# A change to a kernel

A Trainium2 kernel in raw Bass. Each change is traced through the code before it is run; then its result is given, and at the end why.

## The inputs

From the reference program:

~~~python
D_MODEL = 1024
BATCH = 1
SEQ = 256
DEPTH = 1
DEC_BATCH = 8
DEC_SEQ = 4
PAST_LEN = 2048
PAGE_SIZE = 128
HEAD_DIM = 64
D_MIX = D_MODEL
N_HEADS_A = 6
N_HEADS_B = 6
N_GROUPS_C = 4
D_A = N_HEADS_A * HEAD_DIM
D_B = N_HEADS_B * HEAD_DIM
D_C = D_MIX - D_A - D_B
C_GROUP = D_C // N_GROUPS_C
POOL_WINDOWS = (2, 4, 8, 16)
POOL_BUF = max(POOL_WINDOWS) - 1
CONV_A = 3
CONV_B = 31
D_IN = 3 * D_A + 2 * D_B + D_C
IN_SPLITS = (D_A, 2 * D_A, 3 * D_A, 3 * D_A + D_B, 3 * D_A + 2 * D_B)
N_EXPERTS = 64
TOP_K = 8
N_EXPERT_GROUPS = 8
TOPK_GROUPS = 4
D_EXPERT = 256
D_SHARED = 256
ROUTED_SCALE = 2.5
N_MOD = 6
EPS = 1e-6
kernel_name = 'hybrid_conv_pool_moe_adaln_decode_step'
_drawn_inputs = setup_inputs
def setup_inputs(seed: int = 0) -> dict:
    key = jax.random.key(seed)
    ks = iter(jax.random.split(key, 40))
    def nrm(shape, s):
        return jax.random.normal(next(ks), shape, jnp.float32) * s
    L = DEPTH
    return {
        'x_prompt': nrm((BATCH, SEQ, D_MODEL), 1.0),
        'x_sample': nrm((DEC_BATCH, DEC_SEQ, D_MODEL), 1.0),
        'c_prompt': nrm((BATCH, D_MODEL), 1.0),
        'c_sample': nrm((DEC_BATCH, D_MODEL), 1.0),
        'state_conv_a': nrm((L, DEC_BATCH, CONV_A - 1, D_A), 1.0),
        'state_conv_b': nrm((L, DEC_BATCH, CONV_B - 1, D_B), 1.0),
        'state_pool': nrm((L, DEC_BATCH, POOL_BUF, D_C), 1.0),
        'w_ada': nrm((L, D_MODEL, N_MOD * D_MODEL), 0.5 * D_MODEL ** -0.5),
        'b_ada': nrm((L, N_MOD * D_MODEL), 0.02),
        'norm_mix_g': 1.0 + nrm((L, D_MODEL), 0.02),
        'w_in': nrm((L, D_MODEL, D_IN), D_MODEL ** -0.5),
        'conv_a_w': nrm((L, CONV_A, D_A), CONV_A ** -0.5),
        'conv_b_w': nrm((L, CONV_B, D_B), CONV_B ** -0.5),
        'conv_b_bias': nrm((L, D_B), 0.02),
        'ln_b_g': 1.0 + nrm((L, D_B), 0.02),
        'ln_b_b': nrm((L, D_B), 0.02),
        'pool_w': nrm((L, N_GROUPS_C, C_GROUP, C_GROUP), C_GROUP ** -0.5),
        'pool_scale': 1.0 + nrm((L, D_C), 0.1),
        'w_out': nrm((L, D_MIX, D_MODEL), D_MIX ** -0.5),
        'norm_ffn_g': 1.0 + nrm((L, D_MODEL), 0.02),
        'w_router': nrm((L, D_MODEL, N_EXPERTS), D_MODEL ** -0.5),
        'router_bias': nrm((L, N_EXPERTS), 0.01),
        'w_gate': nrm((L, N_EXPERTS, D_MODEL, D_EXPERT), D_MODEL ** -0.5),
        'w_up': nrm((L, N_EXPERTS, D_MODEL, D_EXPERT), D_MODEL ** -0.5),
        'w_down': nrm((L, N_EXPERTS, D_EXPERT, D_MODEL), D_EXPERT ** -0.5),
        'ws_gate': nrm((L, D_MODEL, D_SHARED), D_MODEL ** -0.5),
        'ws_up': nrm((L, D_MODEL, D_SHARED), D_MODEL ** -0.5),
        'ws_down': nrm((L, D_SHARED, D_MODEL), D_SHARED ** -0.5),
        'final_norm_g': 1.0 + nrm((D_MODEL,), 0.02),
    }
def setup_inputs(seed=0):
    import zlib
    import numpy as np
    out = dict(_drawn_inputs(seed))
    spreads = {}
    factors = {'conv_b_bias': 3.368,
     'ln_b_g': 31.863,
     'ln_b_b': 27.723,
     'final_norm_g': 20.378,
     'pool_scale': 5.577,
     'norm_ffn_g': 3.841,
     'router_bias': 2.67}
    for name, (base, spread) in spreads.items():
        noise = np.random.default_rng([zlib.crc32(name.encode()), seed]).standard_normal(out[name].shape)
        drawn = base * np.exp(spread * noise) if base else spread * noise
        out[name] = __import__('jax').numpy.asarray(drawn.astype(out[name].dtype))
    for name, factor in factors.items():
        out[name] = (out[name] * factor).astype(out[name].dtype)
    return out
~~~

## The kernel

This version passes the check below. Parts that the changes do not touch are left out, as marked.

~~~python
from contextlib import ExitStack
import concourse.bass as bass
from concourse import mybir
F32 = mybir.dt.float32
F32R = mybir.dt.float32r
ALU = mybir.AluOpType
ACT = mybir.ActivationFunctionType
AX_X = mybir.AxisListType.X
P = 128
D = 1024
C = D // P
SEQ, NSEQ, STEPS = 256, 8, 4
NS = NSEQ * STEPS
T = SEQ + NS
TT = 96
NT = T // TT
# ... lines 17 to 23 left out
E, F = 64, 256
GROUPS, TOPG = 8, 4
FC = F // P
# ... lines 27 to 29 left out
CAP = 64
MAXQ = E + T * 8 // CAP
NQ = MAXQ + 4
N_SEQ_ALL = NSEQ + 1
class Jobs:
    def __init__(self):
        self.names, self.bank, self.reader = [], {}, {}
    def add(self, name, bank, reader):
        self.names.append(name)
        self.bank[name], self.reader[name] = bank, reader
    def full(self, name):
# ... lines 41 to 44 left out
    def before(self, name):
# ... lines 46 to 98 left out
def layer(nc, x_prompt, x_sample, c_prompt, c_sample, state_a, state_b, state_p, w_ada, b_ada, norm_mix_g,
          w_in, conv_a_w, conv_b_w, conv_b_bias, ln_b_g, ln_b_b, pool_w, pool_scale, w_out, norm_ffn_g,
          w_router, router_bias, w_gate, w_up, w_down, ws_gate, ws_up, ws_down, final_norm_g,
          y_prompt, y_sample, na_p, nb_p, np_p, na_s, nb_s, np_s):
    J = plan_jobs()
    with ExitStack() as ctx:
        ctx.enter_context(nc.allow_non_contiguous_dma(reason="small vectors and state rows"))
        base = (nc.sbuf_base + 63) // 64 * 64
        def at(kb, name, shape, dt=F32):
            size = 4
            for k in shape[1:]:
                size *= k
            assert base + int(kb * 1024) + size <= nc.sbuf_top, name
            return nc.alloc_sbuf_tensor_at(name, shape, dt, offset=base + int(kb * 1024))
        def sem(name):
            return ctx.enter_context(nc.semaphore(name))
        gu_hi = at(0, "gu_hi", [P, 2, C, 2 * F], F32R)
        gu_lo = at(32, "gu_lo", [P, 2, C, 2 * F], F32R)
# ... lines 117 to 123 stand in the diff
        xT = at(161, "xT", [P, C, T])
        h_hi = at(170, "h_hi", [P, C, T], F32R)
        h_lo = at(179, "h_lo", [P, C, T], F32R)
        hid = at(188, "hid", [P, FC, T])
        hid_hi = at(190.25, "hid_hi", [P, FC, T], F32R)
# ... lines 129 to 141 stand in the diff
        w_out_sb = at(113, "w_out_sb", [P, C, D])
        cat = at(152, "cat", [P, C, T])
# ... lines 144 to 162 left out
        ident = at(196.5, "ident", [P, P])
        ones = at(197, "ones", [P, P])
        rstd = at(197.5, "rstd", [P, T])
        smallv = at(198.75, "smallv", [P, 3, C])
# ... lines 167 to 177 stand in the diff
        pw = at(204.5, "pw", [P, CC, P])
        invc = at(205.5, "invc", [P, CC, KP])
        cT = at(205.625, "cT", [P, C, N_SEQ_ALL])
        iota_i = at(206, "iota_i", [P, KP], mybir.dt.int32)
# ... lines 182 to 187 left out
        c_tok = at(88, "c_tok", [N_SEQ_ALL, D])
        c_sil = at(92, "c_sil", [N_SEQ_ALL, D])
        new_rows = at(170, "new_rows", [NS, 6, DA])
        w_rt = at(188, "w_rt", [P, C, E])
        bias_rt = at(190.25, "bias_rt", [TT, E])
        score = at(199, "score", [TT, NT, E])
        sel = at(199.75, "sel", [TT, NT, E])
        biased = at(203.375, "biased", [TT, NT, E])
        rt_a = at(204.125, "rt_a", [TT, NT, E])
        pair = at(204.875, "pair", [TT, NT * GROUPS, GROUPS])
# ... lines 198 to 202 left out
        before = at(207.375, "before", [TT, TT])
        cum = at(203.375, "cum", [P, E])
        tq_a = at(203.625, "tq_a", [P, E])
        tq_b = at(203.875, "tq_b", [P, E])
# ... lines 207 to 213 stand in the diff
        gu_ps = ctx.enter_context(nc.psum_tensor("gu_ps", [P, 4, 512], F32))
        bank4 = ctx.enter_context(nc.psum_tensor("bank4", [P, 512], F32))
        y_ps = ctx.enter_context(nc.psum_tensor("y_ps", [P, 2 * 512], F32))
        bank7 = ctx.enter_context(nc.psum_tensor("bank7", [P, 512], F32))
        bank = [gu_ps[:, i, :] for i in range(4)] + [bank4[:, :], y_ps[:, 0:512], y_ps[:, 512:], bank7[:, :]]
        def tile(name):
            return bank[J.bank[name]]
# ... lines 221 to 231 left out
        pads, pw_z = sem("pads"), sem("pw_z")
# ... lines 233 to 243 left out
        ln_mean, ln_sq_ready = sem("ln_mean"), sem("ln_sq_ready")
        cat_a, cat_b = sem("cat_a"), sem("cat_b")
# ... lines 246 to 259 stand in the diff
        mid_full = sem("mid_full")
        scat_done, gvec_done = sem("scat_done"), sem("gvec_done")
# ... lines 262 to 264 left out
        y_hi_done, y_lo_done = sem("y_hi_done"), sem("y_lo_done")
        down_full = sem("down_full")
# ... lines 267 to 272 stand in the diff
        def load_flag(eng, row, q):
            return eng.value_load(tab[0:1, row, bass.ds(q, 1)], min_val=0, max_val=E - 1)
        block = ctx.enter_context(nc.Block())
        @block.sync
        def _(sp):
            sp.dma_start(c_tok[0:1, :], c_prompt).then_inc(c_in, 16)
            sp.dma_start(c_tok[1:N_SEQ_ALL, :], c_sample).then_inc(c_in, 16)
            xs = x_sample.rearrange("b t d -> (b t) d")
            sp.dma_start(x_tok[:, 0, :], x_prompt[0, 0:TT, :]).then_inc(x_in, 16)
            sp.dma_start(x_tok[:, 1, :], x_prompt[0, TT:2 * TT, :]).then_inc(x_in, 16)
            sp.dma_start(x_tok[0:SEQ - 2 * TT, 2, :], x_prompt[0, 2 * TT:SEQ, :]).then_inc(x_in, 16)
            sp.dma_start(x_tok[SEQ - 2 * TT:TT, 2, :], xs).then_inc(x_in, 16)
            def load_ada(order, group):
                slot = order % 2
                sp.dma_start(ada[slot][:, :, :],
                             w_ada[0, :, group * D:(group + 1) * D].rearrange("(c p) n -> p c n", p=P)
                             ).then_inc(ada_in[slot], 16)
            load_ada(1, 1)
            sp.wait_ge(psum_full, J.full("hist_p"))
            load_ada(0, 0)
            w_in_v = w_in[0].rearrange("(c p) n -> p c n", p=P)
            for i, (a, b) in enumerate(((3 * DA, 3 * DA + 2 * DB), (0, 3 * DA), (3 * DA + 2 * DB, 3 * DA + 2 * DB + DC))):
                sp.dma_start(w_in_sb[:, :, a:b], w_in_v[:, :, a:b]).then_inc(win_in[i], 16)
            sp.wait_ge(psum_full, J.full("mod1"))
            load_ada(1, 2)
            sp.wait_ge(psum_full, J.full("mod0"))
            load_ada(0, 3)
            sp.wait_ge(psum_full, J.full("mod2"))
            load_ada(1, 4)
            sp.wait_ge(psum_full, J.full("mod3"))
            load_ada(0, 5)
            sp.wait_ge(psum_full, J.full("mod4"))
# ... lines 305 to 332 stand in the diff
            sp.dma_start(yp[TT:2 * TT, :], y_tok[:, 1, :]).then_inc(y_out, 16)
            sp.dma_start(yp[2 * TT:SEQ, :], y_tok[0:SEQ - 2 * TT, 2, :]).then_inc(y_out, 16)
            sp.dma_start(ys, y_tok[SEQ - 2 * TT:TT, 2, :]).then_inc(y_out, 16)
            sp.wait_ge(y_out, 64)
            sp.wait_ge(state_out, 16 * (5 + 3 * NSEQ))
        @block.gpsimd
        def _(pool):
            nc.gpsimd.memset(ident[:, :], 0.0).then_inc(ident_z, 1)
            nc.gpsimd.memset(ones[:, :], 1.0).then_inc(consts, 1)
            pool.wait_ge(ident_z, 1)
            nc.gpsimd.affine_select(out=ident[:, :], in_=ident[:, :], compare_op=ALU.not_equal, fill=1.0, base=0,
                                    pattern=[[-1, P]], channel_multiplier=1).then_inc(consts, 1)
            nc.gpsimd.memset(fold[:, :], 0.0).then_inc(ident_z, 1)
            nc.gpsimd.memset(before[:, :], 1.0).then_inc(ident_z, 1)
            pool.wait_ge(ident_z, 3)
            for i in range(2):
                nc.gpsimd.affine_select(out=fold[:, :], in_=fold[:, :], compare_op=ALU.not_equal, fill=1.0,
                                        base=-i * CAP, pattern=[[-1, CAP]], channel_multiplier=1).then_inc(ident_z, 1)
# ... lines 351 to 357 stand in the diff
            nc.gpsimd.memset(pc[:, :, 0:SP], 0.0).then_inc(pads, 1)
            nc.gpsimd.memset(pw[:, :, :], 0.0).then_inc(pw_z, 1)
            nc.gpsimd.iota(iota_i[:, :], pattern=[[1, KP]], base=1, channel_multiplier=0).then_inc(pads, 1)
            nc.gpsimd.memset(lower[:, :, :], 1.0).then_inc(lowmask, 1)
            pool.wait_ge(lowmask, 1)
            nc.gpsimd.affine_select(out=lower[:, :, :], in_=lower[:, :, :], compare_op=ALU.is_ge, fill=0.0, base=-1,
                                    pattern=[[1, GROUPS], [-1, GROUPS]], channel_multiplier=0).then_inc(lowmask, 1)
            for i, v in enumerate((norm_mix_g[0], norm_ffn_g[0], final_norm_g)):
# ... lines 366 to 380 left out
            pool.wait_ge(pads, 6)
# ... lines 382 to 403 left out
            for buf, first, chunks, start, hist in ((ua, 0, CA, WA, SA), (ub, CA, CB, WB, SB), (pc, CA + CB, CC, WP, SP)):
                nc.gpsimd.tensor_copy(steps[:, first:first + chunks, :].rearrange("p m (b l) -> p m b l", b=NSEQ),
# ... lines 406 to 416 left out
            pool.wait_ge(psum_full, J.full("ln_var"))
            pool.dma_start(w_rt[:, :, :], w_router[0].rearrange("(c p) n -> p c n", p=P)).then_inc(router_in, 16)
            pool.dma_start(bias_rt[:, :], router_bias.broadcast_to([TT, E])).then_inc(router_in, 16)
            def gu_low2(n, slot):
# ... lines 421 to 444 stand in the diff
        def modulate_prompt(act, h, i, shift):
            act.wait_ge(xn_ready[i], 1)
# ... lines 447 to 450 left out
        def _(act):
            act.dma_start(rows[0:KB, :], conv_b_w[0]).then_inc(rows_in, 16)
            act.dma_start(rows[KB:KB + KA, :], conv_a_w[0]).then_inc(rows_in, 16)
            for i, v in enumerate((conv_b_bias, ln_b_g, ln_b_b)):
# ... lines 455 to 464 left out
            def ready(name):
                act.wait_ge(psum_full, J.full(name))
                return tile(name)
            for c in range(C):
                nc.scalar.activation(xT[:, c, :], ready(f"x{c}")[:, 0:T], ACT.Copy).then_inc(act_read, 1)
# ... lines 470 to 476 left out
            for m in range(CA):
                nc.scalar.activation(cat[:, CA + m, :], ready(f"xa{m}")[:, 0:T], ACT.Copy).then_inc(act_read, 1)
                ps = ready(f"ca{m}")
                nc.scalar.activation(ua[:, m, SA:WA], ps[:, 0:SEQ], ACT.Copy)
                nc.scalar.activation(ua[:, m, WA:].rearrange("p (b l) -> p b l", b=NSEQ)[:, :, SA:],
                                     ps[:, SEQ:T].rearrange("p (b l) -> p b l", b=NSEQ), ACT.Copy).then_inc(act_read, 1)
                nc.scalar.activation(ba[:, m, :], ready(f"ba{m}")[:, 0:T], ACT.Copy).then_inc(act_read, 1)
            for m in range(CC):
                ps = ready(f"pc{m}")
                nc.scalar.activation(pc[:, m, SP:WP], ps[:, 0:SEQ], ACT.Copy)
                nc.scalar.activation(pc[:, m, WP:].rearrange("p (b l) -> p b l", b=NSEQ)[:, :, SP:],
                                     ps[:, SEQ:T].rearrange("p (b l) -> p b l", b=NSEQ), ACT.Copy).then_inc(act_read, 1)
            for i, (name, rows_n, cols) in enumerate((("new_a_prompt", SA, DA), ("new_a_sample", NS, DA),
                                                      ("new_b_prompt", SB, DB), ("new_b_sample", NS, DB),
                                                      ("new_p_prompt", SP, DC), ("new_p_sample", NS, DC))):
                nc.scalar.activation(new_rows[0:rows_n, i, 0:cols], ready(name)[0:rows_n, 0:cols],
                                     ACT.Copy).then_inc(act_read, 1)
            act.wait_ge(dve_read, J.read("ln_var"))
            nc.scalar.activation(rstd[:, :], rstd[:, :], ACT.Sqrt).then_inc(ln_rt, 1)
            act.wait_ge(lnn, 1)
            act.wait_ge(ua_done, 2 * CA)
# ... lines 498 to 504 stand in the diff
            act.wait_ge(h_sample[1], 1)
            act.wait_ge(h_prompt[1], C)
            act.wait_ge(state_out, 16 * (5 + 3 * NSEQ))
            nc.scalar.activation(h_hi[:, :, :], hT[:, :, :], ACT.Copy).then_inc(h_hi_ready, 1)
            ps = ready("router")
            nc.scalar.activation(score[:, :, :], ps[0:TT, 0:NT * E].rearrange("p (a e) -> p a e", a=NT),
                                 ACT.Sigmoid).then_inc(act_read, 1)
# ... lines 512 to 532 stand in the diff
                    act.wait_ge(y_full, q)
                    act.wait_ge(gvec_done, q)
                    nc.scalar.activation(y_hi[:, :], y_ps[:, :], ACT.Copy, scale=gvec[:, 1 - s:2 - s])\
                        .then_inc(y_hi_done, 1)
                act.wait_ge(mid_full, q + 1)
                nc.scalar.activation(silg[:, :, :], bank[1][:, 0:FC * CAP].rearrange("p (f j) -> p f j", f=FC),
                                     ACT.Silu).then_inc(silg_done, 1)
# ... lines 540 to 572 stand in the diff
                act.wait_ge(yt_full, k + 1)
                nc.scalar.activation(y_tok[:, k // 2, (k % 2) * 512:(k % 2) * 512 + 512], bank[1 + k][0:TT, :],
                                     ACT.Copy).then_inc(y_copied, 1)
        def add_down(q):
            nc.vector.wait_ge(acc_added, q * C + C)
            for c in range(C):
                nc.vector.wait_ge(down_full, q * C + c + 1)
                nc.vector.tensor_tensor(acc[:, c, :], bank[5 + c % 3][:, 0:T], acc[:, c, :], ALU.add)\
                    .then_inc(acc_added, 1)
            nc.vector.wait_ge(acc_added, q * C + 2 * C)
        @block.vector
        def _(dve):
            steps = [0]
            def chain(ins):
                steps[0] += 1
                ins.then_inc(vstep, 1)
                dve.wait_ge(vstep, steps[0])
            def ready(name):
                dve.wait_ge(psum_full, J.full(name))
# ... lines 592 to 594 left out
            dve.wait_ge(pads, 6)
            chain(nc.vector.tensor_copy(place[:, :], place_i[:, :]))
# ... lines 597 to 632 left out
            def rms(h, i, name, shift):
# ... lines 634 to 641 left out
                nc.vector.tensor_tensor(sample(h), sample(h), mod[:, shift, :, 1:].unsqueeze(3)
                                        .broadcast_to([P, C, NSEQ, STEPS]), ALU.add).then_inc(h_sample[i], 1)
# ... lines 644 to 703 left out
            dve.wait_ge(psum_full, J.full("new_b_sample"))
# ... lines 705 to 710 left out
            nc.vector.tensor_tensor(gu_lo[:, 0, 0:CV, :], raw_gu(0)[:, 0:CV, :], gu_hi[:, 0, 0:CV, :].bitcast(F32),
                                    ALU.subtract).then_inc(gu_lo_done, 1)
# ... lines 713 to 727 left out
            for k in range(2 * NT):
                dve.wait_ge(tok_hi_ready, k + 1)
                cols = slice((k % 2) * 512, (k % 2) * 512 + 512)
                nc.vector.tensor_tensor(tok_lo[:, k // 2, cols], ready(f"ht{k}")[0:TT, :],
                                        tok_hi[:, k // 2, cols].bitcast(F32), ALU.subtract).then_inc(dve_read, 1)
# ... lines 733 to 774 left out
            chain(nc.vector.scalar_tensor_tensor(gates[:, :, :], biased[:, :, :], SCALE,
                                                 gsum[:, 1, :].unsqueeze(2).broadcast_to([TT, NT, E]), ALU.mult,
                                                 ALU.mult))
# ... lines 778 to 784 stand in the diff
                .then_inc(sh_lo, 1)
            ps = ready("rank")
            nc.vector.scalar_tensor_tensor(rankm[:, :, :], ps[0:TT, 0:NT * E].rearrange("p (a e) -> p a e", a=NT), 1.0,
                                           sel[:, :, :], ALU.add, ALU.mult)
            nc.vector.tensor_copy(tq_a[:, :], ps[:, NT * E:NT * E + E]).then_inc(dve_read, 1)
            dve.wait_ge(dve_read, J.read("rank"))
            chain(nc.vector.tensor_scalar(rankm[:, :, :], rankm[:, :, :], -1.0, None, ALU.add))
            chain(nc.vector.tensor_scalar(tq_b[:, :], tq_a[:, :], float(CAP), 1.0, ALU.is_gt, ALU.add))
            for k in range(2, (T - 1) // CAP + 1):
                chain(nc.vector.scalar_tensor_tensor(tq_b[:, :], tq_a[:, :], float(k * CAP), tq_b[:, :], ALU.is_gt,
# ... lines 795 to 811 left out
            chain(nc.vector.tensor_scalar(col[:, 5:6], col[:, 0:1], float(E - 2), None, ALU.is_lt))
            chain(nc.vector.tensor_tensor(col[:, 2:3], col[:, 2:3], col[:, 5:6], ALU.mult))
            chain(nc.vector.tensor_scalar(col[:, 0:1], col[:, 0:1], float(E - 1), None, ALU.min))
            for r, c in enumerate((3, 0, 2, 4)):
                ins = nc.vector.tensor_scalar(diag[:, r, :], ident[:, :], col[:, c:c + 1], None, ALU.mult)
# ... lines 817 to 819 left out
            chain(nc.vector.tensor_copy(base_q[:, :], ps[:, 0:P]))
            nc.vector.tensor_copy(tab[:, :, :], ps[0:1, P:4 * P].rearrange("p (r q) -> p r q", r=3)).then_inc(dve_read, 1)
            dve.wait_ge(dve_read, J.read("tables"))
            nc.vector.tensor_copy(n_chunks[:, :], cum[0:1, E - 1:E]).then_inc(tab_ready, 1)
            dve.wait_ge(tab_ready, 1)
            dve.wait_ge(gu_hi_done, 2)
            nc.vector.tensor_tensor(gu_lo[:, 1, 0:CV, :], raw_gu(1)[:, 0:CV, :], gu_hi[:, 1, 0:CV, :].bitcast(F32),
                                    ALU.subtract).then_inc(gu_lo_done, 1)
# ... lines 828 to 848 stand in the diff
                                                   ALU.mult, ALU.subtract).then_inc(y_lo_done, 1)
                dve.wait_ge(silg_done, q + 1)
                if before:
                    dve.wait_ge(hg_lo_done, q)
                nc.vector.tensor_tensor(hidg[:, :, :], silg[:, :, :],
# ... lines 854 to 870 stand in the diff
                    slot = (e + 1) % 2
                    dve.wait_ge(gu_hi_done, e + 4)
                    nc.vector.tensor_tensor(
                        gu_lo[:, bass.ds(slot, 1), 0:CV, :].rearrange("p a c n -> p (a c n)"),
                        gu_raw[:, bass.ds(slot, 1), 0:CV, :, :].rearrange("p a c g f -> p (a c g f)"),
# ... lines 876 to 888 stand in the diff
            chain(nc.vector.tensor_tensor(tmps[:, :, :, :], sample(acc), mod[:, 5, :, 1:].unsqueeze(3)
                                          .broadcast_to([P, C, NSEQ, STEPS]), ALU.mult))
# ... lines 891 to 893 left out
            mean_square(bank[0], D, x2_mean)
# ... lines 895 to 900 left out
        def _(pe):
            def start(name):
                last = J.before(name)
                if last is not None:
                    pe.wait_ge(act_read if J.reader[last] == "act" else dve_read, J.read(last))
# ... lines 906 to 933 left out
            def modulation(order, g):
                slot, nth = order % 2, {1: 1, 0: 1, 2: 2, 3: 2, 4: 3, 5: 3}[g]
                pe.wait_ge(ada_in[slot], 16 * nth)
# ... lines 937 to 1033 left out
            for a in range(NT):
                ins = nc.tensor.matmul(ps[:, NT * E:NT * E + E], ones[0:TT, :], sel[:, a, :], start=(a == 0),
                                       stop=(a == NT - 1))
            done(ins)
            def ring(c, round_):
                if c >= 3:
                    pe.wait_ge(acc_added, round_ * C + C + c - 2)
                return bank[5 + c % 3][:, 0:T]
            pe.wait_ge(sh_lo, 1)
            pe.wait_ge(d_lo_done, 1)
            pe.wait_ge(d_lo2_done, 1)
            for c in range(C):
                cols = slice(c * P, (c + 1) * P)
                exact(ring(c, 0), [((d_hi[:, f, cols], d_lo[:, f, cols]), (hid_hi[:, f, :], hid_lo[:, f, :]))
                                   for f in range(FC)]).then_inc(down_full, 1)
# ... lines 1049 to 1072 stand in the diff
                if before_it:
                    e_before = load_flag(pe, 0, q - 1)
                    pe.wait_ge(hg_lo_done, q)
                    pe.wait_ge(d_lo_done, e_before + 2)
                    pe.wait_ge(d_lo2_done, e_before + 2)
                    pe.wait_ge(acc_added, q * C + C)
                    for half in range(2):
                        cols = slice(half * 512, half * 512 + 512)
                        for f in range(FC):
                            for w in (d_lo, d_hi):
                                ins = nc.tensor.matmul(y_ps[:, cols], hg_hl[:, f, :], w[:, f, cols],
                                                       start=(f == 0 and w is d_lo), stop=(f == FC - 1 and w is d_hi))
                    ins.then_inc(y_full, 1)
                if before_it:
                    pe.wait_ge(scat_done, q)
# ... lines 1088 to 1105 stand in the diff
                    for c in range(C):
                        cols = slice(c * P, (c + 1) * P)
                        ps = ring(c, q)
                        nc.tensor.matmul(ps, y_lo[:, cols], scat[:, 1 - s, :], start=True, stop=False)
                        nc.tensor.matmul(ps, y_hi[:, cols], scat[:, 1 - s, :], start=False, stop=True)\
                            .then_inc(down_full, 1)
# ... lines 1112 to 1123 stand in the diff
            ins.then_inc(x2_square, 1)
            pe.wait_ge(yn_ready, C)
            for a in range(NT):
                for half in range(2):
                    for q in range(4):
                        c = 4 * half + q
                        ins = nc.tensor.transpose(bank[1 + 2 * a + half][0:TT, q * P:(q + 1) * P],
                                                  yT[:, c, a * TT:(a + 1) * TT], ident[:, :])
                    ins.then_inc(yt_full, 1)
_INS = ["x_prompt", "x_sample", "c_prompt", "c_sample", "state_conv_a", "state_conv_b", "state_pool", "w_ada", "b_ada",
        "norm_mix_g", "w_in", "conv_a_w", "conv_b_w", "conv_b_bias", "ln_b_g", "ln_b_b", "pool_w", "pool_scale",
        "w_out", "norm_ffn_g", "w_router", "router_bias", "w_gate", "w_up", "w_down", "ws_gate", "ws_up", "ws_down",
        "final_norm_g"]
_OUTS = [(1, SEQ, D), (NSEQ, STEPS, D), (1, 1, SA, DA), (1, 1, SB, DB), (1, 1, SP, DC),
# ... lines 1138 to 1153 left out
~~~

## The check

Each version is built for the chip and then run in the instruction-level simulator with its race detector on. The run must end, and the outputs must be finite and agree with the reference within bounds. A version can fail by a data race, a semaphore race, a deadlock, NaN or inf, wrong values, a read of memory that it has not written, or a refusal by the build. The simulator fills memory that was never written with NaN and refuses most reads of bytes that still belong to an earlier tile.

## Change 1, to the kernel above

~~~diff
--- before.py
+++ after.py
@@ -117,7 +117,7 @@
         d_hi = at(64, "d_hi", [P, FC, D], F32R)
         d_lo = at(72, "d_lo", [P, FC, D], F32R)
         gu_raw = at(80, "gu_raw", [P, 2, C, 2, F])
-        d_raw = at(112, "d_raw", [P, 2, FC, D])
+        d_raw = at(112, "d_raw", [P, FC, D])
         tok_hi = at(128, "tok_hi", [TT, NT, D], F32R)
         tok_lo = at(140, "tok_lo", [TT, NT, D], F32R)
         acc = at(152, "acc", [P, C, T])
@@ -129,13 +129,15 @@
         hid_lo = at(192.5, "hid_lo", [P, FC, T], F32R)
         y_hi = at(170, "y_hi", [P, D], F32R)
         y_lo = at(174, "y_lo", [P, D], F32R)
-        xg_hl = at(178, "xg_hl", [P, C, 2 * CAP], F32R)
-        gu_tok = at(182, "gu_tok", [P, 2 * F])
-        hg_hl = at(184, "hg_hl", [P, FC, 2 * CAP], F32R)
-        scat = at(185, "scat", [P, 2, T], F32R)
-        silg = at(187.25, "silg", [P, FC, CAP])
-        hidg = at(188, "hidg", [P, FC, CAP])
-        gvec = at(188.5, "gvec", [P, 2])
+        xg_hl = [at(120, "xg_hl0", [P, 2, C, 2 * CAP], F32R),
+                 at(178, "xg_hl1", [P, 2, C, 2 * CAP], F32R)]
+        gu_tok = at(186, "gu_tok", [P, 2 * F])
+        hg_hl = at(188, "hg_hl", [P, FC, 2 * CAP], F32R)
+        scat = at(189, "scat", [P, 2, T], F32R)
+        silg = at(191.25, "silg", [P, FC, CAP])
+        hidg = at(191.75, "hidg", [P, FC, CAP])
+        gvec = at(192.25, "gvec", [P, 2])
+        gate_col = at(192.3125, "gate_col", [TT, 2, 2, NT])
         w_in_sb = at(0, "w_in_sb", [P, C, 3 * DA + 2 * DB + DC])
         x_tok = at(68.25, "x_tok", [TT, NT, D])
         ada = [at(81, "ada0", [P, C, D]), at(113, "ada1", [P, C, D])]
@@ -167,11 +169,11 @@
         gates = at(199, "gates", [TT, NT, E])
         rankm = at(199.75, "rankm", [TT, NT, E])
         fold = at(200.5, "fold", [P, CAP])
-        place = at(200.75, "place", [TT, 2 * CAP])
+        place = at(200.75, "place", [TT, CAP])
         base_q = at(201.25, "base_q", [P, P])
         tab = at(201.75, "tab", [1, 3, P], mybir.dt.int32)
         n_chunks = at(203.25, "n_chunks", [1, 1], mybir.dt.int32)
-        pick = at(203.375, "pick", [TT, 2, NT, 2 * CAP], F32R)
+        pick = at(203.375, "pick", [TT, 2, NT, 2, CAP], F32R)
         gmul = at(203.375, "gmul", [P, C, N_SEQ_ALL])
         vecs = at(203.75, "vecs", [P, 3, 38])
         badaT = at(204.25, "badaT", [P, 6, C])
@@ -207,7 +209,7 @@
         col = at(204.125, "col", [P, 8])
         diag = at(204.25, "diag", [P, 4, P])
         q_iota_i = at(202.75, "q_iota_i", [P, 2], mybir.dt.int32)
-        place_i = at(206.875, "place_i", [TT, 2 * CAP], mybir.dt.int32)
+        place_i = at(206.875, "place_i", [TT, CAP], mybir.dt.int32)
         y_tok = at(0, "y_tok", [TT, NT, D])
         yT = at(16, "yT", [P, C, T])
         sqT = at(32, "sqT", [P, C, T])
@@ -246,14 +248,15 @@
         diff_ready = sem("diff_ready")
         h_hi_ready, h_lo_ready, tok_hi_ready = sem("h_hi_ready"), sem("h_lo_ready"), sem("tok_hi_ready")
         lowmask = sem("lowmask")
-        raw_in = {(k, s): sem(f"{k}_in{s}") for k in ("gu", "d") for s in range(2)}
+        gu_in = [sem("gu_in0"), sem("gu_in1")]
+        d_in = sem("d_in")
         gu_hi_done, d_hi_done = sem("gu_hi_done"), sem("d_hi_done")
         gu_lo_done, d_lo_done = sem("gu_lo_done"), sem("d_lo_done")
         gu_lo2_done, d_lo2_done = sem("gu_lo2_done"), sem("d_lo2_done")
         sh_gu_done, sh_silu, sh_hid, sh_hi, sh_lo = sem("sh_gu_done"), sem("sh_silu"), sem("sh_hid"), sem("sh_hi"), sem("sh_lo")
         sel_ready, diag_ready, tab_ready = sem("sel_ready"), sem("diag_ready"), sem("tab_ready")
-        pick_done = sem("pick_done")
-        xg_full = sem("xg_full")
+        pick_done, gate_col_done = sem("pick_done"), sem("gate_col_done")
+        xg_hi_full, xg_lo_full = sem("xg_hi_full"), sem("xg_lo_full")
         xg_hi_done, xg_lo_done = sem("xg_hi_done"), sem("xg_lo_done")
         gu_full = sem("gu_full")
         gu_tok_done = sem("gu_tok_done")
@@ -267,6 +270,7 @@
         acc_added = sem("acc_added")
         x2_square, x2_mean = sem("x2_square"), sem("x2_mean")
         yn_ready, yt_full, y_copied = sem("yn_ready"), sem("yt_full"), sem("y_copied")
+        gathered = gu_ps[:, 2:4, :].rearrange("p b (c h j) -> p (b c) h j", c=C // 2, h=2)
         def raw_gu(slot):
             return gu_raw[:, slot, :, :, :].rearrange("p c g f -> p c (g f)")
         CV = C - 2
@@ -305,28 +309,32 @@
             sp.dma_start(w_out_sb[:, :, :], w_out[0].rearrange("(c p) n -> p c n", p=P)).then_inc(wout_in, 16)
             sp.wait_ge(psum_full, J.full("mod5"))
             def load_gu(slot, gate, up):
-                sp.dma_start(gu_raw[:, slot, :, 0, :], gate).then_inc(raw_in["gu", slot], 16)
-                sp.dma_start(gu_raw[:, slot, :, 1, :], up).then_inc(raw_in["gu", slot], 16)
-            def load_d(slot, w):
-                sp.dma_start(d_raw[:, slot, :, :], w).then_inc(raw_in["d", slot], 16)
+                sp.dma_start(gu_raw[:, slot, :, 0, :], gate).then_inc(gu_in[slot], 16)
+                sp.dma_start(gu_raw[:, slot, :, 1, :], up).then_inc(gu_in[slot], 16)
+            def load_d(w):
+                sp.dma_start(d_raw[:, :, :], w).then_inc(d_in, 16)
             def expert(w, e):
                 return w[0, bass.ds(e, 1)].rearrange("e (c p) n -> p (e c) n", p=P)
             load_gu(0, ws_gate[0].rearrange("(c p) n -> p c n", p=P), ws_up[0].rearrange("(c p) n -> p c n", p=P))
             load_gu(1, expert(w_gate, 0), expert(w_up, 0))
             sp.wait_ge(psum_full, J.full(f"out{C - 1}"))
-            load_d(0, ws_down[0].rearrange("(c p) n -> p c n", p=P))
-            load_d(1, expert(w_down, 0))
-            def load_item(n, slot):
+            load_d(ws_down[0].rearrange("(c p) n -> p c n", p=P))
+            def load_gu_item(n, slot):
                 sp.wait_ge(gu_lo_done, n - 1)
                 sp.wait_ge(gu_lo2_done, n - 1)
                 load_gu(slot, expert(w_gate, n - 1), expert(w_up, n - 1))
-                sp.wait_ge(d_lo_done, n - 1)
-                sp.wait_ge(d_lo2_done, n - 1)
-                load_d(slot, expert(w_down, n - 1))
+            def load_d_item(n):
+                sp.wait_ge(d_lo_done, n)
+                sp.wait_ge(d_lo2_done, n)
+                load_d(expert(w_down, n - 1))
+            load_gu_item(2, 0)
+            load_d_item(1)
             with sp.Fori(0, (E - 2) // 2) as i:
-                load_item(i * 2 + 2, 0)
-                load_item(i * 2 + 3, 1)
-            load_item(E, 0)
+                load_gu_item(i * 2 + 3, 1)
+                load_d_item(i * 2 + 2)
+                load_gu_item(i * 2 + 4, 0)
+                load_d_item(i * 2 + 3)
+            load_d_item(E)
             sp.wait_ge(y_copied, 2 * NT)
             yp, ys = y_prompt[0], y_sample.rearrange("b t d -> (b t) d")
             sp.dma_start(yp[0:TT, :], y_tok[:, 0, :]).then_inc(y_out, 16)
@@ -351,7 +359,7 @@
                 pool.wait_ge(ident_z, 4 + i)
             nc.gpsimd.affine_select(out=before[:, :], in_=before[:, :], compare_op=ALU.is_ge, fill=0.0, base=-1,
                                     pattern=[[1, TT]], channel_multiplier=-1).then_inc(ident_z, 1)
-            nc.gpsimd.iota(place_i[:, :], pattern=[[0, 2], [1, CAP]], base=0, channel_multiplier=0).then_inc(pads, 1)
+            nc.gpsimd.iota(place_i[:, :], pattern=[[1, CAP]], base=0, channel_multiplier=0).then_inc(pads, 1)
             nc.gpsimd.iota(q_iota_i[:, :], pattern=[[1, 2]], base=0, channel_multiplier=1).then_inc(pads, 1)
             nc.gpsimd.memset(ua[:, :, 0:SA], 0.0).then_inc(pads, 1)
             nc.gpsimd.memset(ub[:, :, 0:SB], 0.0).then_inc(pads, 1)
@@ -421,24 +429,24 @@
                 pool.wait_ge(gu_hi_done, n + 1)
                 nc.gpsimd.tensor_tensor(gu_lo[:, slot, CV:, :], raw_gu(slot)[:, CV:, :],
                                         gu_hi[:, slot, CV:, :].bitcast(F32), ALU.subtract).then_inc(gu_lo2_done, 1)
-            def d_low2(n, slot):
+            def d_low2(n):
                 pool.wait_ge(d_hi_done, n + 1)
-                nc.gpsimd.tensor_tensor(d_lo[:, 1, :], d_raw[:, slot, 1, :], d_hi[:, 1, :].bitcast(F32),
+                nc.gpsimd.tensor_tensor(d_lo[:, 1, :], d_raw[:, 1, :], d_hi[:, 1, :].bitcast(F32),
                                         ALU.subtract).then_inc(d_lo2_done, 1)
             gu_low2(0, 0)
-            d_low2(0, 0)
+            d_low2(0)
             pool.wait_ge(sh_gu_done, 1)
             for c in range(C):
                 nc.gpsimd.memset(acc[:, c, :], 0.0).then_inc(acc_added, 1)
             gu_low2(1, 1)
             gu_low2(2, 0)
             with pool.Fori(0, (E - 2) // 2) as i:
-                d_low2(i * 2 + 1, 1)
+                d_low2(i * 2 + 1)
                 gu_low2(i * 2 + 3, 1)
-                d_low2(i * 2 + 2, 0)
+                d_low2(i * 2 + 2)
                 gu_low2(i * 2 + 4, 0)
-            d_low2(E - 1, 1)
-            d_low2(E, 0)
+            d_low2(E - 1)
+            d_low2(E)
         def rsqrt_root(act, i):
             act.wait_ge(dve_read, J.read(f"rms{i + 1}"))
             nc.scalar.activation(rstd[:, :], rstd[:, :], ACT.Sqrt).then_inc(root[i], 1)
@@ -498,7 +506,7 @@
             for m in range(CB):
                 nc.scalar.activation(cat[:, CA + m, :], vb[:, m, :], ACT.Silu, bias=vecs[:, m, 36:37],
                                      scale=vecs[:, m, 35:36]).then_inc(cat_b, 1)
-            act.wait_ge(raw_in["gu", 0], 32)
+            act.wait_ge(gu_in[0], 32)
             nc.scalar.activation(gu_hi[:, 0, :, :], raw_gu(0), ACT.Copy).then_inc(gu_hi_done, 1)
             rsqrt_root(act, 1)
             modulate_prompt(act, hT, 1, 3)
@@ -512,21 +520,22 @@
             for k in range(2 * NT):
                 nc.scalar.activation(tok_hi[:, k // 2, (k % 2) * 512:(k % 2) * 512 + 512], ready(f"ht{k}")[0:TT, :],
                                      ACT.Copy).then_inc(tok_hi_ready, 1)
-            act.wait_ge(raw_in["d", 0], 16)
-            nc.scalar.activation(d_hi[:, :, :], d_raw[:, 0, :, :], ACT.Copy).then_inc(d_hi_done, 1)
-            act.wait_ge(raw_in["gu", 1], 32)
+            act.wait_ge(d_in, 16)
+            nc.scalar.activation(d_hi[:, :, :], d_raw[:, :, :], ACT.Copy).then_inc(d_hi_done, 1)
+            act.wait_ge(gu_in[1], 32)
             nc.scalar.activation(gu_hi[:, 1, :, :], raw_gu(1), ACT.Copy).then_inc(gu_hi_done, 1)
             act.wait_ge(sh_gu_done, 1)
             nc.scalar.activation(hid[:, :, :], gu_ps[:, 0:FC, 0:T], ACT.Silu).then_inc(sh_silu, 1)
             act.wait_ge(sh_hid, 1)
             nc.scalar.activation(hid_hi[:, :, :], hid[:, :, :], ACT.Copy).then_inc(sh_hi, 1)
-            act.wait_ge(raw_in["gu", 0], 64)
+            act.wait_ge(gu_in[0], 64)
             nc.scalar.activation(gu_hi[:, 0, :, :], raw_gu(0), ACT.Copy).then_inc(gu_hi_done, 1)
-            def gather_high(q):
-                act.wait_ge(xg_full, q + 1)
-                nc.scalar.activation(xg_hl[:, :, 0:CAP], bank[2].rearrange("p (c j) -> p c j", c=C), ACT.Copy)\
+            def gather_high(pair, s):
+                act.wait_ge(xg_hi_full, pair + 1)
+                nc.scalar.activation(xg_hl[s][:, :, :, 0:CAP].rearrange("p h c j -> p c h j"), gathered, ACT.Copy)\
                     .then_inc(xg_hi_done, 1)
-            def act_chunk(q, s, before):
+            def act_chunk(q, r, pair, before):
+                s = r % 2
                 act.wait_ge(gu_full, q + 1)
                 nc.scalar.activation(gu_tok[:, :], bank[0], ACT.Copy).then_inc(gu_tok_done, 1)
                 if before:
@@ -540,33 +549,30 @@
                 nc.scalar.activation(scat[:, s, :], bank[4][:, 0:T], ACT.Copy).then_inc(scat_done, 1)
                 act.wait_ge(hidg_done, q + 1)
                 nc.scalar.activation(hg_hl[:, :, 0:CAP], hidg[:, :, :], ACT.Copy).then_inc(hg_hi_done, 1)
-                gather_high(q + 1)
+                if r % 2 == 0:
+                    gather_high(pair + 1, 1 - r // 2)
                 e = load_flag(act, 0, q)
                 split_d = load_flag(act, 2, q)
                 with act.If(split_d == 1):
-                    slot = (e + 1) % 2
-                    act.wait_ge(raw_in["d", 0], ((e + 1) // 2) * 16 + 16)
-                    act.wait_ge(raw_in["d", 1], ((e + 2) // 2) * 16)
-                    act.wait_ge(gu_full, 1)
-                    nc.scalar.activation(d_hi[:, :, :], d_raw[:, bass.ds(slot, 1), :, :].rearrange("p a f n -> p (a f) n"),
-                                         ACT.Copy).then_inc(d_hi_done, 1)
+                    act.wait_ge(d_in, e * 16 + 32)
+                    nc.scalar.activation(d_hi[:, :, :], d_raw[:, :, :], ACT.Copy).then_inc(d_hi_done, 1)
                 split_gu = load_flag(act, 1, q)
                 with act.If(split_gu == 1):
                     slot = (e + 1) % 2
-                    act.wait_ge(raw_in["gu", 0], ((e + 3) // 2) * 32 + 32)
-                    act.wait_ge(raw_in["gu", 1], ((e + 4) // 2) * 32)
+                    act.wait_ge(gu_in[0], ((e + 3) // 2) * 32 + 32)
+                    act.wait_ge(gu_in[1], ((e + 4) // 2) * 32)
                     act.wait_ge(gu_full, 1)
                     nc.scalar.activation(gu_hi[:, bass.ds(slot, 1), :, :].rearrange("p a c n -> p (a c n)"),
                                          gu_raw[:, bass.ds(slot, 1), :, :, :].rearrange("p a c g f -> p (a c g f)"),
                                          ACT.Copy).then_inc(gu_hi_done, 1)
             act.wait_ge(tab_ready, 1)
             last = act.value_load(n_chunks[0:1, 0:1], min_val=E, max_val=MAXQ)
-            gather_high(0)
-            act_chunk(0, 0, False)
-            with act.Fori(0, MAXQ // 2) as i:
-                with act.If(last > i * 2):
-                    act_chunk(i * 2 + 1, 1, True)
-                    act_chunk(i * 2 + 2, 0, True)
+            gather_high(0, 0)
+            act_chunk(0, 0, 0, False)
+            with act.Fori(0, MAXQ // 4) as i:
+                with act.If(last > i * 4):
+                    for r in range(1, 5):
+                        act_chunk(i * 4 + r, r % 4, i * 2 + r // 2, True)
             act.wait_ge(x2_mean, 1)
             nc.scalar.activation(rstd[:, :], rstd[:, :], ACT.Sqrt).then_inc(root[2], 1)
             for k in range(2 * NT):
@@ -778,7 +784,7 @@
             dve.wait_ge(sh_silu, 1)
             nc.vector.tensor_tensor(hid[:, :, :], hid[:, :, :], gu_ps[:, FC:2 * FC, 0:T], ALU.mult).then_inc(sh_hid, 1)
             dve.wait_ge(d_hi_done, 1)
-            nc.vector.tensor_tensor(d_lo[:, 0, :], d_raw[:, 0, 0, :], d_hi[:, 0, :].bitcast(F32), ALU.subtract)\
+            nc.vector.tensor_tensor(d_lo[:, 0, :], d_raw[:, 0, :], d_hi[:, 0, :].bitcast(F32), ALU.subtract)\
                 .then_inc(d_lo_done, 1)
             dve.wait_ge(sh_hi, 1)
             nc.vector.tensor_tensor(hid_lo[:, :, :], hid[:, :, :], hid_hi[:, :, :].bitcast(F32), ALU.subtract)\
@@ -828,21 +834,25 @@
             dve.wait_ge(gu_hi_done, 3)
             nc.vector.tensor_tensor(gu_lo[:, 0, 0:CV, :], raw_gu(0)[:, 0:CV, :], gu_hi[:, 0, 0:CV, :].bitcast(F32),
                                     ALU.subtract).then_inc(gu_lo_done, 1)
-            def places(q, s, e):
+            def places(q, e, s, half):
+                nc.vector.tensor_copy(gate_col[:, s, half, :],
+                                      gates[:, :, bass.ds(e, 1)].rearrange("p a e -> p (a e)")).then_inc(gate_col_done, 1)
                 nc.vector.scalar_tensor_tensor(
-                    pick[:, s, :, :], place[:, :].unsqueeze(1).broadcast_to([TT, NT, 2 * CAP]),
-                    base_q[0:TT, bass.ds(q, 1)], rankm[:, :, bass.ds(e, 1)].broadcast_to([TT, NT, 2 * CAP]),
+                    pick[:, s, :, half, :], place[:, :].unsqueeze(1).broadcast_to([TT, NT, CAP]),
+                    base_q[0:TT, bass.ds(q, 1)], rankm[:, :, bass.ds(e, 1)].broadcast_to([TT, NT, CAP]),
                     ALU.add, ALU.is_equal).then_inc(pick_done, 1)
-            def gather_low(q):
-                dve.wait_ge(xg_full, q + 1)
-                nc.vector.tensor_copy(xg_hl[:, :, CAP:], bank[3].rearrange("p (c j) -> p c j", c=C))\
+            def gather_low(pair, s):
+                dve.wait_ge(xg_lo_full, pair + 1)
+                nc.vector.tensor_copy(xg_hl[s][:, :, :, CAP:].rearrange("p h c j -> p c h j"), gathered)\
                     .then_inc(xg_lo_done, 1)
-            def dve_chunk(q, s, before):
-                e = load_flag(dve, 0, q)
-                e_next = load_flag(dve, 0, q + 1)
-                if before:
-                    dve.wait_ge(mid_full, q)
-                places(q + 1, 1 - s, e_next)
+            def dve_chunk(q, r, pair, before):
+                s = r % 2
+                if r % 2 == 0:
+                    next_experts = [load_flag(dve, 0, q + 2), load_flag(dve, 0, q + 3)]
+                    if before:
+                        dve.wait_ge(mid_full, q)
+                    for half, e in enumerate(next_experts):
+                        places(q + 2 + half, e, 1 - r // 2, half)
                 if before:
                     dve.wait_ge(y_hi_done, q)
                     nc.vector.scalar_tensor_tensor(y_lo[:, :], y_ps[:, :], gvec[:, 1 - s:2 - s], y_hi[:, :].bitcast(F32),
@@ -854,17 +864,18 @@
                                         bank[1][:, FC * CAP:2 * FC * CAP].rearrange("p (f j) -> p f j", f=FC),
                                         ALU.mult).then_inc(hidg_done, 1)
                 nc.vector.tensor_copy(gvec[:, s:s + 1], bank[1][:, FC * 2 * CAP:FC * 2 * CAP + 1]).then_inc(gvec_done, 1)
-                gather_low(q + 1)
                 dve.wait_ge(hg_hi_done, q + 1)
                 nc.vector.tensor_tensor(hg_hl[:, :, CAP:], hidg[:, :, :], hg_hl[:, :, 0:CAP].bitcast(F32), ALU.subtract)\
                     .then_inc(hg_lo_done, 1)
+                if r % 2:
+                    gather_low(pair + 1, 1 - r // 2)
                 if before:
                     add_down(q)
+                e = load_flag(dve, 0, q)
                 split_d = load_flag(dve, 2, q)
                 with dve.If(split_d == 1):
                     dve.wait_ge(d_hi_done, e + 2)
-                    nc.vector.tensor_tensor(d_lo[:, 0, :], d_raw[:, bass.ds((e + 1) % 2, 1), 0, :]
-                                            .rearrange("p a n -> p (a n)"), d_hi[:, 0, :].bitcast(F32),
+                    nc.vector.tensor_tensor(d_lo[:, 0, :], d_raw[:, 0, :], d_hi[:, 0, :].bitcast(F32),
                                             ALU.subtract).then_inc(d_lo_done, 1)
                 split_gu = load_flag(dve, 1, q)
                 with dve.If(split_gu == 1):
@@ -876,13 +887,14 @@
                         gu_hi[:, bass.ds(slot, 1), 0:CV, :].bitcast(F32).rearrange("p a c n -> p (a c n)"),
                         ALU.subtract).then_inc(gu_lo_done, 1)
             last = dve.value_load(n_chunks[0:1, 0:1], min_val=E, max_val=MAXQ)
-            places(0, 0, 0)
-            gather_low(0)
-            dve_chunk(0, 0, False)
-            with dve.Fori(0, MAXQ // 2) as i:
-                with dve.If(last > i * 2):
-                    dve_chunk(i * 2 + 1, 1, True)
-                    dve_chunk(i * 2 + 2, 0, True)
+            places(0, 0, 0, 0)
+            places(1, load_flag(dve, 0, 1), 0, 1)
+            gather_low(0, 0)
+            dve_chunk(0, 0, 0, False)
+            with dve.Fori(0, MAXQ // 4) as i:
+                with dve.If(last > i * 4):
+                    for r in range(1, 5):
+                        dve_chunk(i * 4 + r, r % 4, i * 2 + r // 2, True)
             for c in range(C):
                 nc.vector.scalar_tensor_tensor(xT[:, c, 0:SEQ], acc[:, c, 0:SEQ], mod[:, 5, c, 0:1], xT[:, c, 0:SEQ],
                                                ALU.mult, ALU.add)
@@ -1049,24 +1061,33 @@
             pe.wait_ge(diag_ready, 1)
             done(nc.tensor.matmul(start("tables"), ones[:, :], diag[:, :, :].rearrange("p r q -> p (r q)"),
                                   start=True, stop=True))
-            def gather(q, s):
-                pe.wait_ge(pick_done, q + 1)
-                for b, tok in ((2, tok_hi), (3, tok_lo)):
-                    for c in range(C):
-                        for a in range(NT):
-                            ins = nc.tensor.matmul(bank[b][:, c * CAP:(c + 1) * CAP], tok[:, a, c * P:(c + 1) * P],
-                                                   pick[:, s, a, 0:CAP], start=(a == 0), stop=(a == NT - 1))
-                ins.then_inc(xg_full, 1)
-            def pe_chunk(q, s, before_it):
+            def gather(tok, s, full):
+                for c in range(C):
+                    for a in range(NT):
+                        ins = nc.tensor.matmul(gathered[:, c, :, :].rearrange("p h j -> p (h j)"),
+                                               tok[:, a, c * P:(c + 1) * P],
+                                               pick[:, s, a, :, :].rearrange("p h j -> p (h j)"),
+                                               start=(a == 0), stop=(a == NT - 1))
+                ins.then_inc(full, 1)
+            def gather_high(pair, s, first):
+                pe.wait_ge(pick_done, pair * 2 + 2)
+                if not first:
+                    pe.wait_ge(xg_lo_done, pair)
+                gather(tok_hi, s, xg_hi_full)
+            def gather_low(pair, s):
+                pe.wait_ge(xg_hi_done, pair + 1)
+                gather(tok_lo, s, xg_lo_full)
+            def pe_chunk(q, r, pair, before_it):
+                s, half, t = r % 2, r % 2, r // 2
                 e = load_flag(pe, 0, q)
-                pe.wait_ge(xg_hi_done, q + 1)
-                pe.wait_ge(xg_lo_done, q + 1)
+                pe.wait_ge(xg_hi_done, pair + 1)
+                pe.wait_ge(xg_lo_done, pair + 1)
                 pe.wait_ge(gu_lo_done, e + 2)
                 pe.wait_ge(gu_lo2_done, e + 2)
                 slot = (e + 1) % 2
                 for k in range(C):
                     for w in (gu_lo, gu_hi):
-                        ins = nc.tensor.matmul(bank[0], xg_hl[:, k, :],
+                        ins = nc.tensor.matmul(bank[0], xg_hl[t][:, half, k, :],
                                                w[:, bass.ds(slot, 1), k, :].rearrange("p a n -> p (a n)"),
                                                start=(k == 0 and w is gu_lo), stop=(k == C - 1 and w is gu_hi))
                 ins.then_inc(gu_full, 1)
@@ -1088,18 +1109,25 @@
                     pe.wait_ge(gvec_done, q)
                     pe.wait_ge(silg_done, q)
                     pe.wait_ge(hidg_done, q)
-                for a in range(NT):
-                    nc.tensor.transpose(bank[4][:, a * TT:(a + 1) * TT], pick[:, s, a, :].bitcast(F32),
-                                        ident[0:TT, 0:TT])
-                for a in range(NT):
-                    nc.tensor.matmul(bank[1][:, 2 * FC * CAP:2 * FC * CAP + 1], pick[:, s, a, :].bitcast(F32),
-                                     gates[:, a, bass.ds(e, 1)], start=(a == 0), stop=(a == NT - 1))
+                for rows_at in (0, CAP):
+                    for a in range(NT):
+                        nc.tensor.matmul(bank[4][rows_at:rows_at + CAP, a * TT:(a + 1) * TT],
+                                         pick[:, t, a, half, :].bitcast(F32), ident[0:TT, 0:TT], start=True, stop=True)
+                pe.wait_ge(gate_col_done, q + 1)
+                for rows_at in (0, CAP):
+                    for a in range(NT):
+                        nc.tensor.matmul(bank[1][rows_at:rows_at + CAP, 2 * FC * CAP:2 * FC * CAP + 1],
+                                         pick[:, t, a, half, :].bitcast(F32), gate_col[:, t, half, a:a + 1],
+                                         start=(a == 0), stop=(a == NT - 1))
                 pe.wait_ge(gu_tok_done, q + 1)
                 for j in range(2 * FC):
                     ins = nc.tensor.matmul(bank[1][:, j * CAP:(j + 1) * CAP], gu_tok[:, j * P:(j + 1) * P], fold[:, :],
                                            start=True, stop=True)
                 ins.then_inc(mid_full, 1)
-                gather(q + 1, 1 - s)
+                if half == 0:
+                    gather_high(pair + 1, 1 - t, False)
+                else:
+                    gather_low(pair + 1, 1 - t)
                 if before_it:
                     pe.wait_ge(y_hi_done, q)
                     pe.wait_ge(y_lo_done, q)
@@ -1112,12 +1140,13 @@
             pe.wait_ge(dve_read, J.read("tables"))
             pe.wait_ge(tab_ready, 1)
             last = pe.value_load(n_chunks[0:1, 0:1], min_val=E, max_val=MAXQ)
-            gather(0, 0)
-            pe_chunk(0, 0, False)
-            with pe.Fori(0, MAXQ // 2) as i:
-                with pe.If(last > i * 2):
-                    pe_chunk(i * 2 + 1, 1, True)
-                    pe_chunk(i * 2 + 2, 0, True)
+            gather_high(0, 0, True)
+            gather_low(0, 0)
+            pe_chunk(0, 0, 0, False)
+            with pe.Fori(0, MAXQ // 4) as i:
+                with pe.If(last > i * 4):
+                    for r in range(1, 5):
+                        pe_chunk(i * 4 + r, r % 4, i * 2 + r // 2, True)
             pe.wait_ge(sq_ready[2], 1)
             for c in range(C):
                 ins = nc.tensor.matmul(bank[0][:, 0:T], ones[:, :], sqT[:, c, :], start=(c == 0), stop=(c == C - 1))
~~~

### Trace

1. Hunks in order.
- Allocations: `d_raw` loses its slot dimension (112 to 120 KiB). `xg_hl` becomes two 8 KiB buffers at 120 and 178. `gu_tok`, `hg_hl`, `scat`, `silg`, `hidg` and `gvec` move, and `gate_col` is new.
- `place` and `place_i` shrink to 64 columns; `pick` becomes `[TT, 2, NT, 2, CAP]`.
- Semaphores: `raw_in` becomes `gu_in` and `d_in`; `gate_col_done` is new; `xg_full` splits into hi and lo.
- `gathered` is a view over banks 2 and 3.
- SP: single-buffered d loads in a new order. Pool: the place iota, and `d_low2` without a slot.
- ACT, DVE, PE: gathers run per pair of chunks, loops unroll by four, and bank 4 and the gate column are written in two 64-row halves.

2. Bytes. `xg_hl` is 2·8·128·4 = 8192 B, so 120–128 and 178–186. `gu_tok` takes 186–188, `hg_hl` 188–189, `scat` (2304 B) 189–191.25, `silg` to 191.75, `hidg` to 192.25. `gvec` is 8 B, and `gate_col` is 48 B at 192.3125, below 192.5. `xg_hl0` ends where `tok_hi` begins; `y_lo` ends at 178. `pick` is 3072 B as before. Nothing new overlaps within the loop.

3. Do the moved buffers overwrite live `hid`, `hid_hi`, `h_hi` or `h_lo`? `gate_col` lies in `hid_hi` (190.25–192.5), f=1, and the first `places` writes it early. The shared down matmuls read `hid_hi`, and the PE issues them before the "tables" matmul. DVE copies `base_q` and `tab` from the tables result and then waits on `dve_read` and `tab_ready`, all before `places(0, 0, 0, 0)`. The Trainium skill's TensorE page states that matmuls complete in program order, so a tables result implies those reads ended. ACT writes `hg_hl` and `scat` over `hid` and `hid_hi` after `mid_full`, later on the PE still. `gu_tok` and `xg_hl1` sit over `h_hi` and `h_lo`, whose shared gate/up reads precede `gu_full`.

4. `xg_hl0` lies on old `d_raw` slot 1 and on `ada1` and `w_out_sb`. The old slot-1 load waited only for `J.full(f"out{C - 1}")`, so the region was free by then. The first write now follows `xg_hi_full`, which is later on the PE. Lines 144 to 162 are left out; the old load covered the same bytes.

5. SP d loads. Item n (expert n-1) waits for `d_lo_done` and `d_lo2_done` ≥ n, meaning items 0..n-1 are split. Order: gu2, d1, then i=0: gu3, d2, gu4, d3; i=30: gu63, d62, gu64, d63; finally d64. ACT for expert e waits `d_in` ≥ 16e+32: e=0 needs two loads, e=63 needs 65. That matches shared plus 64. Only one d load is in flight, so a partial count cannot satisfy a wait for an earlier one.

6. Can that order hang? Splitting expert e's d needs d(e+1), preceded by gu(e+2), which waits for `gu_lo_done` ≥ e+1, i.e. item e, split before expert e-1 started. Splitting gu item e+3 needs gu(e+3), preceded by d(e+1), which waits for item e of d, split in the first chunk of e-1. Pool's order d1, gu3, d2, gu4 matches the ACT order. No cycle.

7. The dropped `gu_full, 1` wait in the d split: `act_chunk` has already waited `gu_full` ≥ q+1. At q=0 that covers the shared down reads of `d_hi`; later the y matmuls are covered by `y_full` ≥ q.

8. Loop arithmetic. MAXQ = 64+36 = 100, so 25 trips. i=0: q=1..4, r=1,2,3,0, pairs 0,1,1,2. A middle trip, i=12: q=49..52, pairs 24,25,25,26. i=24: q=97..100, pairs 48,49,49,50. Pair = q//2 and t = pair mod 2 throughout. With n chunks, the last executed is 4·((n-1)//4)+4 ≥ n, so the down pass of n-1 always runs. The largest lookup is q+3 = 103, inside the 128 columns.

9. More surplus chunks than before now run, up to n+3. Do they select tokens? Base and flags for q ≥ n come from lines 795 to 811, which are left out. The visible clamp bounds e at 63. The old loop ran chunk n always, and n+1 when n was odd. This stays open as a residual risk.

10. `pick` and `gate_col` counts. Two initial `places`, then two per even chunk: after chunk q=2p, the total is 2p+4. PE `gather_high(p+1)` wants 2(p+1)+2 = 2p+4. Equal. PE waits `gate_col_done` ≥ q+1, and the writes arrive in q order. Reuse: even chunk q rewrites slot 1-t, last read in chunk q-1 before the fold matmul that raises `mid_full` to q, and DVE waits for exactly that. `gather_low` of chunk q-1 reads slot t, a different one.

11. Gather banks. PE high(0), ACT reads, `xg_hi_done`=1, PE low(0), DVE reads, `xg_lo_done`=1. In chunk 0, high(1) waits `xg_lo_done` ≥ 1; in chunk 1, low(1) waits `xg_hi_done` ≥ 2, which ACT raises at the end of chunk 0; in chunk 2 the PE requires both ≥ 2. At q=50, pair 25: both ≥ 26, then high(26) waits for low 26. Reads and writes of banks 2 and 3 alternate strictly, so no collision.

12. Does any engine block first? In an odd chunk DVE runs `gather_low` before `add_down`, and the PE issues its low gather before the scatter ring. In an even chunk `places` precedes everything in DVE, and its `mid_full` ≥ q comes from the previous PE chunk. No wait points backwards.

13. Rewriting `xg_hl[1 - t]`: its last readers are the gate/up matmuls of chunk q-1, earlier on the PE than the gather ACT or DVE waits for.

14. Shapes. `gathered` splits 512 into 4·2·64, and (b c) merges since 512 = 4·128. Each output is 128 columns in one bank. One `start` per c clears the bank's bits only after earlier groups finished, and the data stays. Hi and lo land in columns 0..63 and 64..127 of `[h, c]`, which `xg_hl[t][:, half, k, :]` reads as 128×128.

15. Half-row matmuls: lhsT `[96, 64]`, outputs at partitions 0 and 64, both column-tile starts the skill allows. Operands are plain F32 after bitcast. Rows j and j+64 get the same pick, as the doubled `place` gave before. The gate groups cover separate quadrants, run in turn, and are all overwritten with `start`. WAR on banks 1 and 4 is held by `scat_done`, `gvec_done`, `silg_done` and `hidg_done`.

16. `gates[:, :, bass.ds(e, 1)].rearrange("p a e -> p (a e)")` merges a trailing size-1 dimension after a stride of 64. Mathematically it is one stride; the builder's handling is not shown. Register use also grows with four unrolled chunks, and that limit is not shown either.

17. End: the last chunk has r%4=0, so ACT ends with a gather read of banks 2 and 3. The later transposes follow ACT's `root[2]` activation, DVE and `yn_ready`. ACT is FIFO, so that is closed.

18. Weighing: no fault on the printed lines. The riskiest new access is `gate_col` written over `hid_hi`, closed by DVE's wait on the tables result after the shared down matmuls. Residual risks are the surplus chunks' hidden base and the builder items of step 16. The forecast is a pass.

Verdict before the run: it passes the check (chance of passing: 79 in 100).

### Result

The version deadlocked.

~~~text
DeadlockException: Deadlock detected!
simulate(): machine quiescent with 43 timeline(s) still parked — deadlock:
  core 0 I-2123: parked on SemWait { wait: SyncWait { sync_type: semaphore, id: 188, ant_name: Some("down_full"), wait_mode: sem_ge_reg, wait_value: None, wait_reg: Some("DVE_tmp_2120") }, receive_overhead_ns: 7 }
  core 0 I-227: parked on SemWait { wait: SyncWait { sync_type: semaphore, id: 159, ant_name: Some("d_lo_done"), wait_mode: sem_ge_reg, wait_value: None, wait_reg: Some("SP_tmp_216") }, receive_overhead_ns: 0 }
  core 0 I-380: parked on SemWait { wait: SyncWait { sync_type: semaphore, id: 157, ant_name: Some("d_hi_done"), wait_mode: sem_ge_reg, wait_value: None, wait_reg: Some("Pool_tmp_377") }, receive_overhead_ns: 35 }
  core 0 I-4118: parked on SemWait { wait: SyncWait { sync_type: semaphore, id: 174, ant_name: Some("xg_hi_done"), wait_mode: sem_ge_reg, wait_value: None, wait_reg: Some("PE_tmp_4115") }, receive_overhead_ns: 29 }
[cut]
~~~

## Trying a fix

The message parks the PE on `xg_hi_done` and DVE on `down_full`, both with register counts, so inside the loops. `pe_chunk` sets `half` to `r % 2`, but the y pass then runs `for half in range(2):` in the same function and leaves 1. Chunk 0 skips that pass, and chunk 1 wants 1 anyway. In chunk 2 the PE takes `gather_low(2, 0)` and waits for `xg_hi_done` 3. ACT can raise that only after `xg_hi_full` 3, which the skipped `gather_high` would give. DVE has no low gather there and sits in `add_down(2)`, before the PE's scatter. SP and Pool wait behind the splits. Change 1 gave the name a meaning after the loop. `half` must survive the y pass, also for `pick` and `gate_col`; renaming the loop variable supplies that.

~~~diff
--- before.py
+++ after.py
@@ -1098,6 +1098,6 @@
                     pe.wait_ge(d_lo2_done, e_before + 2)
                     pe.wait_ge(acc_added, q * C + C)
-                    for half in range(2):
-                        cols = slice(half * 512, half * 512 + 512)
+                    for y_half in range(2):
+                        cols = slice(y_half * 512, y_half * 512 + 512)
                         for f in range(FC):
                             for w in (d_lo, d_hi):
~~~

With its own loop variable the y pass leaves `half` at `r % 2`, so even chunks gather high and odd chunks gather low on the PE, as ACT and DVE expect, and `pick` and `gate_col` are read at the right half. No count or byte changes. What the hang hid remains: values from the half-row matmuls, the surplus chunks up to n+3 whose bases rest on left-out lines, and races late in the loop. The printed waits look sound, so a pass is likely. Chance of passing: 86 in 100.

The patched version passed the check.

The run confirms the cause and the patch: the full check passes with only the y loop's variable renamed. It cures the fault. It adds no wait and gives up neither an overlap nor any part of the change. The surplus chunks are shown correct only for the check's inputs, and the patched version was not run on a chip. No second loop in the printed `pe_chunk` lines rebinds a name used later.

## Why change 1 failed

The deciding rule is Python scoping: a `for` loop has no scope of its own, so after `for half in range(2):` the name of the enclosing function keeps the last value. The wrong branch is built into the PE's instructions, so a chip would hang too. The passing kernel already had that loop, but its `pe_chunk` used no other `half`; it gathered in every chunk with `gather(q + 1, 1 - s)`.

The trace in hindsight. Step 12 is false: "No wait points backwards." Step 11 is right for chunks 0 and 1, but at q=50 it let the even chunk gather high, and its strict alternation on banks 2 and 3 rests on that branch. Step 18's "no fault on the printed lines" falls with them. None of these steps followed `half` from its assignment through the printed y block to `if half == 0`. Running chunk 2 line by line would have shown 1 instead of 0.

Step 10 likewise matched its counts to a `gather_high` that the even chunks from 2 on never reach. Step 15 did not check which half `pick[:, t, a, half, :]` and `gate_col[:, t, half, a:a + 1]` read: in those chunks it is the other chunk's, so scatter and gates would likely have been wrong had the run gone on (not run). Step 14's use of `half` for `xg_hl` is right, since that line comes before the loop. The doubts of steps 9 and 16 are not this fault: the build accepted the code, the hang came in chunk 2, before any surplus chunk, and the patched version passed with those lines unchanged.

To carry over. When a change adds a Python variable to a function that emits instructions, search every line between its assignment and each use, the unchanged ones too, for a loop or an assignment that rebinds the name. Hand-run a chunk that takes that branch, not only the first.
